# A change to a kernel

A Trainium2 kernel in Tile. Each change is traced through the code before it is run; then its result is given, and at the end why.

## The inputs

From the reference program:

~~~python
D_MODEL = 1024
BATCH = 1
SEQ = 512
DEPTH = 2
N_MIXERS = 2
N_RET = (DEPTH + 1) // 2
N_LRU = DEPTH // 2
RET_HEADS = D_MODEL // 256
RET_DK = 256
RET_DV = 2 * RET_DK
RET_QK_W = RET_HEADS * RET_DK
RET_V_W = RET_HEADS * RET_DV
RET_CHUNK = 128
ROPE_BASE = 10000.0
LRU_WIDTH = 1536
LRU_BLOCK = 256
LRU_BLOCKS = LRU_WIDTH // LRU_BLOCK
LRU_CONV = 4
LRU_C = 8.0
D_FF = ((8 * D_MODEL // 3 + 255) // 256) * 256
NORM_EPS = 1e-6
kernel_name = "hybrid_retention_rglru_sandwich"
_drawn_inputs = setup_inputs
def setup_inputs(seed: int = 0) -> dict:
    key = jax.random.key(seed)
    ks = jax.random.split(key, 16)
    f32 = jnp.float32
    def normal(k, shape, fan_in):
        return jax.random.normal(k, shape, f32) * (fan_in ** -0.5)
    x = jax.random.normal(ks[0], (BATCH, SEQ, D_MODEL), f32)
    ret_w_in = normal(ks[1], (N_RET, D_MODEL, 2 * RET_QK_W + 2 * RET_V_W), D_MODEL)
    ret_w_out = normal(ks[2], (N_RET, RET_V_W, D_MODEL), RET_V_W)
    lru_w_in = normal(ks[3], (N_LRU, D_MODEL, 2 * LRU_WIDTH), D_MODEL)
    lru_conv_w = normal(ks[4], (N_LRU, LRU_CONV, LRU_WIDTH), LRU_CONV)
    lru_conv_b = 0.01 * jax.random.normal(ks[5], (N_LRU, LRU_WIDTH), f32)
    lru_gate_w = normal(ks[6], (N_LRU, 2, LRU_BLOCKS, LRU_BLOCK, LRU_BLOCK), LRU_BLOCK)
    lru_gate_b = 0.01 * jax.random.normal(ks[7], (N_LRU, 2, LRU_BLOCKS, LRU_BLOCK), f32)
    a0 = jax.random.uniform(ks[8], (N_LRU, LRU_WIDTH), f32, minval=0.9, maxval=0.999)
    lru_a_param = jnp.log(a0) - jnp.log1p(-a0)
    lru_w_out = normal(ks[9], (N_LRU, LRU_WIDTH, D_MODEL), LRU_WIDTH)
    norm_g = 1.0 + 0.02 * jax.random.normal(ks[10], (DEPTH, 4, D_MODEL), f32)
    ffn_w_in = normal(ks[11], (DEPTH, D_MODEL, 2 * D_FF), D_MODEL)
    ffn_w_out = normal(ks[12], (DEPTH, D_FF, D_MODEL), D_FF)
    return {"x": x, "ret_w_in": ret_w_in, "ret_w_out": ret_w_out,
            "lru_w_in": lru_w_in, "lru_conv_w": lru_conv_w, "lru_conv_b": lru_conv_b,
            "lru_gate_w": lru_gate_w, "lru_gate_b": lru_gate_b, "lru_a_param": lru_a_param,
            "lru_w_out": lru_w_out, "norm_g": norm_g,
            "ffn_w_in": ffn_w_in, "ffn_w_out": ffn_w_out}
def setup_inputs(seed=0):
    import zlib
    import numpy as np
    out = dict(_drawn_inputs(seed))
    spreads = {}
    factors = {'lru_gate_b': 22.854}
    for name, (base, spread) in spreads.items():
        noise = np.random.default_rng([zlib.crc32(name.encode()), seed]).standard_normal(out[name].shape)
        drawn = base * np.exp(spread * noise) if base else spread * noise
        out[name] = __import__('jax').numpy.asarray(drawn.astype(out[name].dtype))
    for name, factor in factors.items():
        out[name] = (out[name] * factor).astype(out[name].dtype)
    return out
~~~

## The kernel

This version passes the check below.

~~~python
import heapq
from contextlib import ExitStack
import numpy as np
import concourse.bass as bass
import concourse.tile as tile
from concourse import mybir
from concourse._compat import with_exitstack
F32 = mybir.dt.float32
F32R = mybir.dt.float32r
I32 = mybir.dt.int32
AF = mybir.ActivationFunctionType
ALU = mybir.AluOpType
P = 128
S = 512
D = 1024
KD = D // P
HEADS = 4
RW = 1536
NT = RW // P
NB = 6
DFF = 2816
KF = DFF // P
EPS = 1e-6
GAMMA_L0 = -5.0
HALVES = ((0, S // 2), (S // 2, S))
FIRST = 3
LRU_ORDER = [(s[:-1], int(s[-1])) for s in "y0 y1 y2 u0 u1 lg0 u2 lg1 u3 lg2 u4 lg3 y3 u5 lg4 y4 y5 lg5".split()]
BIG = 60
WRAW = 3
WBUF = 8
AHEAD = 3
ACC = 6
NS_PER_COL = 0.4224
W_SUM = 2500
W_SUM2 = 3000
W_R = 2600
class Later:
    def __init__(self):
        self.now, self.queue, self.n = 0.0, [], 0
    def after(self, ns, fn):
        heapq.heappush(self.queue, (self.now + ns, self.n, fn))
        self.n += 1
    def seq(self, *steps):
        steps[0]()
        if len(steps) > 1:
            self.after(steps[1], lambda: self.seq(*steps[2:]))
    def pop(self):
        due, _, fn = heapq.heappop(self.queue)
        self.now = max(self.now, due)
        fn()
    def step(self, ns):
        end = self.now + ns
        while self.queue and self.queue[0][0] <= end:
            self.pop()
        self.now = end
    def until(self, cond):
        while not cond():
            self.pop()
@with_exitstack
def trunk(ctx: ExitStack, tc: tile.TileContext, t: dict):
    nc = tc.nc
    act, dve, pool, pe = nc.scalar, nc.vector, nc.gpsimd, nc.tensor
    cp = ctx.enter_context(tc.tile_pool(name="cp", bufs=1))
    bp = ctx.enter_context(tc.tile_pool(name="bp", bufs=BIG))
    wp = ctx.enter_context(tc.tile_pool(name="wp", bufs=WBUF))
    sp = ctx.enter_context(tc.tile_pool(name="sp", bufs=2))
    pp = ctx.enter_context(tc.tile_pool(name="pp", bufs=ACC, space=bass.MemoryType.PSUM))
    later = Later()
    def big(name, dt=F32):
        return bp.tile([P, S], dt, tag="big", name=name)
    def acc(name):
        return pp.tile([P, S], F32, tag="acc", name=name)
    def aux(name):
        return pp.tile([P, S], F32, tag="aux", name=name, bufs=8 - ACC)
    order, where = [], {}
    def plan(name, w, K, uses=1):
        for c in range(0, K, 4):
            n = min(4, K - c)
            where[name, c] = len(order)
            order.append([f"{name}_{c}", w[:, c:c + n].rearrange("p k m -> p (k m)"), 256 * n, uses])
    def plan_flat(name, parts):
        for c, src in enumerate(parts):
            where[name, c] = len(order)
            order.append([f"{name}_{c}", src, 1024, 1])
    raws, parts = {}, {}
    st = {"raw": 0, "split": 0, "held": 0}
    def load():
        j = st["raw"]
        nm, src, cols, _ = order[j]
        raws[j] = wp.tile([P, 1024], F32, tag="raw", name=f"wr_{nm}", bufs=WRAW)
        nc.sync.dma_start(raws[j][:, :cols], src)
        st["raw"] += 1
    def load_ahead():
        while st["raw"] < min(st["split"] + WRAW, len(order)):
            load()
    def split_next():
        j = st["split"]
        nm, _, cols, _ = order[j]
        if st["raw"] == j:
            load()
        raw = raws.pop(j)
        hi = wp.tile([P, 1024], F32R, tag="whi", name=f"wh_{nm}")
        lo = wp.tile([P, 1024], F32R, tag="wlo", name=f"wl_{nm}")
        act.copy(hi[:, :cols], raw[:, :cols])
        dve.tensor_tensor(lo[:, :cols], raw[:, :cols], hi[:, :cols].bitcast(F32), op=ALU.subtract)
        parts[j] = hi, lo
        st["split"] += 1
        st["held"] += 1
    def advance(i):
        while st["split"] <= min(i + AHEAD, len(order) - 1) and st["held"] < WBUF:
            split_next()
            load_ahead()
    class Chunk:
        def __init__(self, name, c):
            self.i = where[name, c]
        def __enter__(self):
            advance(self.i)
            return parts[self.i]
        def __exit__(self, *_):
            order[self.i][3] -= 1
            if not order[self.i][3]:
                parts.pop(self.i)
                st["held"] -= 1
            later.after(W_SPLIT, lambda: advance(self.i))
    def mm3(out, l, r, first, last):
        (lh, ll), (rh, rl) = l, r
        pe.matmul(out, lhsT=lh, rhs=rh, start=first, stop=False)
        pe.matmul(out, lhsT=lh, rhs=rl, start=False, stop=False)
        pe.matmul(out, lhsT=ll, rhs=rh, start=False, stop=last)
        later.step(3 * out.shape[-1] * NS_PER_COL)
    def products(ps, name, K, X, a, b):
        for c in range(0, K, 4):
            with Chunk(name, c) as (hi, lo):
                for m in range(2):
                    for k in range(c, min(c + 4, K)):
                        later.until(lambda: X[k] is not None)
                        o = (k - c) * 256 + m * P
                        mm3(ps[m][:, a:b], (hi[:, o:o + P], lo[:, o:o + P]),
                            (X[k][0][:, a:b], X[k][1][:, a:b]), k == 0, k == K - 1)
    def group(name, X):
        ps = [acc(f"ps_{name}_{m}") for m in range(2)]
        products(ps, name, KD, X, 0, S)
        return ps
    def joint(names, pss, K, X, a, b):
        for c in range(0, K, 4):
            with ExitStack() as es:
                ws = [es.enter_context(Chunk(n, c)) for n in names]
                for k in range(c, min(c + 4, K)):
                    later.until(lambda: X[k] is not None)
                    for ps, (hi, lo) in zip(pss, ws):
                        for m in range(2):
                            o = (k - c) * 256 + m * P
                            mm3(ps[m][:, a:b], (hi[:, o:o + P], lo[:, o:o + P]),
                                (X[k][0][:, a:b], X[k][1][:, a:b]), k == 0, k == K - 1)
    def first_groups(names, pre):
        pss = [[acc(f"ps_{n}_{m}") for m in range(2)] for n in names]
        a, b = HALVES[0]
        later.until(lambda: pre.halves[0][0] is not None)
        joint(names, pss, KD, pre.halves[0], a, b)
        pre.scale(a, b, 2500)
        a, b = HALVES[1]
        for g, (ps, n) in enumerate(zip(pss, names)):
            products(ps, n, KD, pre.halves[1], a, b)
            if g == 0:
                pre.scale(a, b, 1500)
        return pss
    def split(src, name, put, ns=1200):
        hi, lo = big(f"{name}h", F32R), big(f"{name}l", F32R)
        act.copy(hi, src)
        def low():
            dve.tensor_tensor(lo, src, hi.bitcast(F32), op=ALU.subtract)
            put((hi, lo))
        later.after(ns, low)
    ident = cp.tile([P, P], F32, name="ident")
    ones_sq = cp.tile([P, P], F32, name="ones_sq")
    ng = cp.tile([P, 8, KD], F32, name="ng")
    warm = cp.tile([P, 1], F32, name="warm")
    def rchain(ssq, a, b, n, name, then, wait=2500):
        nt = (b - a) // P
        dgs = []
        def sums():
            ps = aux(f"st_{name}_{a}")
            for i in range(nt):
                pe.matmul(ps[:, i:i + 1], lhsT=ssq[:, a + i * P:a + (i + 1) * P], rhs=ones_sq[:, 0:1], start=True, stop=True)
            m = sp.tile([P, 4], F32, tag="m", name=f"m_{name}_{a}")[:, :nt]
            y = sp.tile([P, 4], F32, tag="y", name=f"y_{name}_{a}", bufs=4)[:, :nt]
            ti = sp.tile([P, 4], I32, tag="ti", name=f"ti_{name}_{a}")[:, :nt]
            tm = sp.tile([P, 4], F32, tag="tm", name=f"tm_{name}_{a}")[:, :nt]
            dve.tensor_scalar(out=m, in0=ps[:, :nt], scalar1=1.0 / n, scalar2=EPS, op0=ALU.mult, op1=ALU.add)
            dve.tensor_scalar(out=ti, in0=m.bitcast(I32), scalar1=1, scalar2=None, op0=ALU.logical_shift_right)
            dve.tensor_scalar(out=y.bitcast(I32), in0=ti, scalar1=-1, scalar2=0x5F3759DF, op0=ALU.mult, op1=ALU.add)
            dve.tensor_scalar(out=m, in0=m, scalar1=-0.5, scalar2=None, op0=ALU.mult)
            for _ in range(3):
                dve.tensor_tensor(tm, y, y, op=ALU.mult)
                dve.tensor_tensor(tm, tm, m, op=ALU.mult)
                dve.scalar_tensor_tensor(out=y, in0=tm, scalar=1.5, in1=y, op0=ALU.add, op1=ALU.mult)
            for i in range(nt):
                dg = sp.tile([P, P], F32, tag="dg", name=f"dg_{name}_{a}_{i}", bufs=4)
                dve.tensor_scalar(out=dg, in0=ident, scalar1=y[:, i:i + 1], scalar2=None, op0=ALU.mult)
                dgs.append(dg)
            later.after(W_R, lambda: spread(y))
        def spread(y):
            pr = aux(f"rb_{name}_{a}")
            for i in range(nt):
                pe.matmul(pr[:, i * P:(i + 1) * P], lhsT=ones_sq, rhs=dgs[i], start=True, stop=True)
            then(pr, y)
        later.after(wait, sums)
    class Pre:
        def __init__(self, gi, name):
            self.gi, self.name = gi, name
            self.tiles = [None] * KD
            self.halves = [[None] * KD, [None] * KD]
            self.there = self.scaled = 0
            self.cols = {}
            self.rb = self.ssq = None
        def high(self, j, x, a, b):
            if self.tiles[j] is None:
                self.tiles[j] = big(f"X{self.name}_{j}h", F32R), big(f"X{self.name}_{j}l", F32R)
            act.activation(self.tiles[j][0][:, a:b], x[:, a:b], AF.Copy, scale=ng[:, self.gi, j:j + 1])
        def low(self, j, x, a, b):
            hi, lo = self.tiles[j]
            dve.scalar_tensor_tensor(out=lo[:, a:b], in0=x[:, a:b], scalar=ng[:, self.gi, j:j + 1],
                                     in1=hi[:, a:b].bitcast(F32), op0=ALU.mult, op1=ALU.subtract)
            for i in range(2):
                if a <= HALVES[i][0] < b:
                    self.halves[i][j] = hi, lo
        def square(self, j, x, a, b, eng):
            if self.ssq is None:
                self.ssq = big(f"pssq_{self.name}")
            if j == 0:
                act.square(self.ssq[:, a:b], x[:, a:b])
                return
            sq = big(f"psq_{self.name}_{j}_{a}")
            act.square(sq[:, a:b], x[:, a:b])
            eng.tensor_tensor(self.ssq[:, a:b], self.ssq[:, a:b], sq[:, a:b], op=ALU.add)
        def scale(self, a, b, wait):
            def then(pr, y):
                if self.rb is None:
                    self.rb = big(f"rb_{self.name}")
                act.copy(self.rb[:, a:b], pr[:, :b - a])
                for i in range((b - a) // P):
                    self.cols[a // P + i] = y[:, i:i + 1]
                self.scaled += 1
            rchain(self.ssq, a, b, D, f"pre{self.name}", then, wait)
    def out_proj(name, K, H, gi, x_src, pre, out, joined=1):
        yg = [big(f"y{name}_{j}") for j in range(KD)]
        ssq = big(f"ssq_{name}")
        xs = [None] * KD
        def tile_done(j, ps, a, b):
            act.activation(yg[j][:, a:b], ps[:, a:b], AF.Copy, scale=ng[:, gi, j:j + 1])
            if j == 0:
                act.square(ssq[:, a:b], ps[:, a:b])
            else:
                sq = big(f"sq_{name}_{j}_{a}")
                act.square(sq[:, a:b], ps[:, a:b])
                later.after(0, lambda: dve.tensor_tensor(ssq[:, a:b], ssq[:, a:b], sq[:, a:b], op=ALU.add))
        def finish(a, b):
            def then(pr, _):
                def add(j):
                    if j < KD:
                        dve.tensor_tensor(yg[j][:, a:b], yg[j][:, a:b], pr[:, :b - a], op=ALU.mult)
                    if 0 < j <= KD:
                        y = yg[j - 1]
                        dve.tensor_tensor(y[:, a:b], y[:, a:b], xs[j - 1][:, a:b], op=ALU.add)
                        nc.sync.dma_start(out[(j - 1) * P:j * P, a:b], y[:, a:b])
                        if pre is not None:
                            pre.high(j - 1, y, a, b)
                            pre.square(j - 1, y, a, b, pool)
                    if j > 1 and pre is not None:
                        pre.low(j - 2, yg[j - 2], a, b)
                    if j <= KD:
                        later.after(STEP if pre is not None else 0, lambda: add(j + 1))
                    elif pre is not None:
                        pre.there += 1
                add(0)
            rchain(ssq, a, b, D, f"post{name}", then, W_SUM if not a else W_SUM2)
        names = [f"{name}{g}" for g in range(4)]
        pss = [[acc(f"ps_{n}_{m}") for m in range(2)] for n in names[:joined]]
        joint(names[:joined], pss, K, H, 0, S)
        for g in range(3):
            if g >= joined:
                pss.append([acc(f"ps_{names[g]}_{m}") for m in range(2)])
                products(pss[g], names[g], K, H, 0, S)
            for m in range(2):
                tile_done(2 * g + m, pss[g][m], 0, S)
        for j in range(KD):
            xs[j] = big(f"xr{name}_{j}")
            pool.dma_start(xs[j], x_src[j * P:(j + 1) * P])
        for a, b in HALVES:
            ps = [acc(f"ps_{names[3]}_{m}_{a}") for m in range(2)]
            products(ps, names[3], K, H, a, b)
            for m in range(2):
                tile_done(6 + m, ps[m], a, b)
            finish(a, b)
    for h in range(HEADS):
        plan(f"q{h}", t["w_q"][h], KD)
        plan(f"k{h}", t["w_k"][h], KD)
        plan_flat(f"v{h}", [t["w_v"][h][:, 2 * c:2 * c + 2].rearrange("p k m -> p (k m)") for c in range(4)])
        for g in range(2):
            plan(f"g{h}_{g}", t["w_g"][2 * h + g], KD)
    def plan_joint(names, ws, K, uses):
        for c in range(0, K, 4):
            n = min(4, K - c)
            for name, w in zip(names, ws):
                where[name, c] = len(order)
                order.append([f"{name}_{c}", w[:, c:c + n].rearrange("p k m -> p (k m)"), 256 * n, uses])
    def plan_out(name, w, K, joined=1):
        plan_joint([f"{name}{g}" for g in range(joined)], [w[g] for g in range(joined)], K, 1)
        for g in range(joined, 4):
            plan(f"{name}{g}", w[g], K, 2 if g == 3 else 1)
    def plan_ffn(layer):
        gs = range(FIRST)
        plan_joint([f"fi{layer}_{g}" for g in gs], [t["w_fi"][layer * KF + g] for g in gs], KD, 2)
        for g in range(FIRST, KF):
            plan(f"fi{layer}_{g}", t["w_fi"][layer * KF + g], KD)
        plan_out(f"fo{layer}_", t["w_fo"][4 * layer:4 * layer + 4], KF)
    plan_out("ro", t["w_ro"], 16)
    plan_ffn(0)
    plan_joint([f"y{g}" for g in range(FIRST)], [t["w_li"][g] for g in range(FIRST)], KD, 2)
    for kind, g in LRU_ORDER[FIRST:]:
        if kind == "lg":
            plan_flat(f"lg{g}", [t["w_lg"][g]])
        else:
            plan(f"{kind}{g}", t["w_li"][g + (NB if kind == "u" else 0)], KD)
    plan_out("lo", t["w_lo"], NT, 2)
    plan_ffn(1)
    pool.memset(warm, 0.0)
    act.activation(warm, warm, AF.Silu)
    pool.memset(ones_sq, 1.0)
    act.dma_start(ng, t["norm_g"])
    pre0 = Pre(0, "r")
    x0 = [big(f"x_{j}") for j in range(KD)]
    for j in range(KD):
        act.dma_start(x0[j], t["x"][j * P:(j + 1) * P])
        if j in (0, 2, 5):
            load()
    pool.dma_start(ident, t["ident"])
    cosr, sinr = big("cosr"), big("sinr")
    cos_raw, sin_raw = big("cos_raw"), big("sin_raw")
    pool.dma_start(cos_raw, t["cos"])
    pool.dma_start(sin_raw, t["sin"])
    for j in range(KD):
        pre0.high(j, x0[j], 0, S)
        if j in (0, 3):
            advance(-AHEAD + (0 if j == 0 else 1))
        pre0.low(j, x0[j], 0, S)
    for j in range(KD):
        pre0.square(j, x0[j], 0, S, dve)
    pre0.there = 2
    X = pre0.halves[0]
    pre0.scale(0, S, 8000)
    def rope(ps, name, put):
        a, b, c, d = (big(f"{name}_{z}") for z in "abcd")
        dve.tensor_tensor(a, ps[0], cosr, op=ALU.mult)
        dve.tensor_tensor(c, ps[0], sinr, op=ALU.mult)
        dve.tensor_tensor(b, ps[1], sinr, op=ALU.mult)
        dve.tensor_tensor(d, ps[1], cosr, op=ALU.mult)
        dve.tensor_tensor(a, a, b, op=ALU.subtract)
        dve.tensor_tensor(c, c, d, op=ALU.add)
        def parts_():
            split(a, f"{name}1", lambda z: put(0, z))
            split(c, f"{name}2", lambda z: put(1, z))
        later.after(3500, parts_)
    Hr = [None] * 16
    for h in range(HEADS):
        dec = sp.tile([P, 640], F32, tag="dec", name=f"dec_{h}", bufs=1)
        pool.dma_start(dec, t["decay"][h])
        q, k = [None, None], [None, None]
        psq = group(f"q{h}", X)
        if not h:
            later.until(lambda: pre0.scaled)
            dve.tensor_tensor(cosr, cos_raw, pre0.rb, op=ALU.mult)
            dve.tensor_tensor(sinr, sin_raw, pre0.rb, op=ALU.mult)
        rb = pre0.rb
        rope(psq, f"q{h}", q.__setitem__)
        rope(group(f"k{h}", X), f"k{h}", k.__setitem__)
        pv = [acc(f"pv{h}_{i}") for i in range(4)]
        for c in range(4):
            with Chunk(f"v{h}", c) as (hi, lo):
                for i in range(4):
                    for kk in range(2):
                        kt = 2 * c + kk
                        mm3(pv[i], (X[kt][0][:, i * P:(i + 1) * P], X[kt][1][:, i * P:(i + 1) * P]),
                            (hi[:, kk * 512:(kk + 1) * 512], lo[:, kk * 512:(kk + 1) * 512]), kt == 0, kt == KD - 1)
        V = [None] * 4
        def center(pv, V, h):
            vs = [big(f"vs{h}_{i}") for i in range(4)]
            sm = sp.tile([P, 4], F32, tag="sm", name=f"sm{h}")
            nm = sp.tile([P, 4], F32, tag="nm", name=f"nm{h}")
            vh = []
            def mean():
                dve.tensor_scalar(out=nm, in0=sm, scalar1=-1.0 / 512, scalar2=None, op0=ALU.mult)
                for i in range(4):
                    vh.append(big(f"v{h}_{i}h", F32R))
                    act.activation(vh[i], vs[i], AF.Identity, bias=nm[:, i:i + 1])
            def low():
                for i in range(4):
                    vl = big(f"v{h}_{i}l", F32R)
                    dve.scalar_tensor_tensor(out=vl, in0=vs[i], scalar=nm[:, i:i + 1], in1=vh[i].bitcast(F32), op0=ALU.add, op1=ALU.subtract)
                    V[i] = vh[i], vl
            for i in range(4):
                act.activation(vs[i], pv[i], AF.Copy, scale=pre0.cols[i], accum_out=sm[:, i:i + 1])
            later.seq(lambda: None, 2800, mean, 1500, low)
        center(pv, V, h)
        later.until(lambda: None not in q + k)
        Sc = [None] * 4
        sh = [big(f"s{h}_{i}h", F32R) for i in range(3)]
        sl = [big(f"s{h}_{i}l", F32R) for i in range(3)]
        for i in range(4):
            q0 = min(i * P, 256)
            n = S - q0
            ps = acc(f"psc{h}_{i}")
            for d in range(2):
                mm3(ps[:, :n], (k[d][0][:, i * P:(i + 1) * P], k[d][1][:, i * P:(i + 1) * P]),
                    (q[d][0][:, q0:], q[d][1][:, q0:]), d == 0, d == 1)
            def weigh(i=i, q0=q0, n=n, ps=ps, Sc=Sc, dec=dec):
                sf = big(f"sf{h}_{i}")
                d0 = P + q0 - i * P
                dve.tensor_tensor(sf[:, :n], ps[:, :n], dec[:, d0:d0 + n], op=ALU.mult)
                o = 256 if i == 3 else 0
                hi, lo = sh[min(i, 2)][:, o:o + n], sl[min(i, 2)][:, o:o + n]
                def low():
                    dve.tensor_tensor(lo, sf[:, :n], hi.bitcast(F32), op=ALU.subtract)
                    Sc[i] = hi, lo, q0, n
                later.seq(lambda: None, 800, lambda: act.copy(hi, sf[:, :n]), 900, low)
            weigh()
        sg = []
        for g in range(2):
            for m, ps in enumerate(group(f"g{h}_{g}", X)):
                gr = big(f"sg{h}_{2 * g + m}")
                dve.tensor_tensor(gr, ps, rb, op=ALU.mult)
                sg.append(gr)
                later.after(700 * (m + 1), lambda gr=gr: act.activation(gr, gr, AF.Silu))
            if h == HEADS - 1:
                for i in range(6 * g, 6 * g + 6):
                    split(Hr[i], f"Hr{i}", lambda z, i=i: Hr.__setitem__(i, z))
        later.until(lambda: None not in V + Sc)
        og = [big(f"og{h}_{e}") for e in range(4)]
        ssq = big(f"ossq{h}")
        for e in range(4):
            ps = acc(f"pav{h}_{e}")
            for i in range(4):
                hi, lo, q0, n = Sc[i]
                mm3(ps[:, q0:], (V[i][0][:, e * P:(e + 1) * P], V[i][1][:, e * P:(e + 1) * P]), (hi, lo), i == 0, i == 3)
            if e == 0:
                act.square(ssq, ps)
            else:
                sq = big(f"osq{h}_{e}")
                act.square(sq, ps)
            dve.tensor_tensor(og[e], ps, sg[e], op=ALU.mult)
            if e:
                dve.tensor_tensor(ssq, ssq, sq, op=ALU.add)
        def then(pr, _, og=og, h=h):
            for e in range(4):
                i = 4 * h + e
                dve.tensor_tensor(og[e], og[e], pr, op=ALU.mult)
                if h < HEADS - 1:
                    Hr[i] = og[e]
                else:
                    split(og[e], f"Hr{i}", lambda z, i=i: Hr.__setitem__(i, z))
        rchain(ssq, 0, S, 512, f"gn{h}", then)
    spill = [t["x1"], t["x2"], t["x3"]]
    pre1 = Pre(2, "f0")
    out_proj("ro", 16, Hr, 1, t["x"], pre1, spill[0])
    def ffn(layer, pre, x_src, nxt, out, mid=None):
        X = pre.halves[0]
        H = [None] * KF
        def done(g, ps):
            gr, ur = big(f"gr{layer}_{g}"), big(f"ur{layer}_{g}")
            dve.tensor_tensor(gr, ps[0], pre.rb, op=ALU.mult)
            dve.tensor_tensor(ur, ps[1], pre.rb, op=ALU.mult)
            later.seq(lambda: None,
                      700, lambda: act.activation(gr, gr, AF.Silu),
                      1000, lambda: dve.tensor_tensor(gr, gr, ur, op=ALU.mult),
                      700, lambda: split(gr, f"Hf{layer}_{g}", lambda z: H.__setitem__(g, z)))
        pss = first_groups([f"fi{layer}_{g}" for g in range(FIRST)], pre)
        later.until(lambda: pre.scaled > 1)
        for g in range(FIRST):
            done(g, pss[g])
        for g in range(FIRST, KF):
            done(g, group(f"fi{layer}_{g}", X))
            if g == 8 and mid:
                mid()
        out_proj(f"fo{layer}_", KF, H, 4 * layer + 3, x_src, nxt, out)
    lv = cp.tile([P, 8, NT], F32, name="lv")
    n8 = cp.tile([P, NT], F32, name="n8")
    p4 = cp.tile([P, NT], F32, name="p4")
    def decay_rates():
        ab = cp.tile([P, NT], F32, name="ab")
        e = cp.tile([P, NT], F32, name="e")
        s = cp.tile([P, NT], F32, name="s")
        s2 = cp.tile([P, NT], F32, name="s2")
        ap_ = lv[:, 7]
        pool.dma_start(lv, t["lru_v"])
        def first():
            act.activation(ab, ap_, AF.Abs)
            act.activation(e, ab, AF.Exp, scale=-1.0)
        def second():
            dve.tensor_scalar(out=s, in0=e, scalar1=2.0, scalar2=None, op0=ALU.add)
            dve.reciprocal(s, s)
            dve.tensor_tensor(s, s, e, op=ALU.mult)
            dve.tensor_tensor(s2, s, s, op=ALU.mult)
            dve.tensor_scalar(out=e, in0=s2, scalar1=2.0 / 17, scalar2=2.0 / 15, op0=ALU.mult, op1=ALU.add)
            for n in (13, 11, 9, 7, 5, 3, 1):
                dve.tensor_tensor(e, e, s2, op=ALU.mult)
                dve.tensor_scalar(out=e, in0=e, scalar1=2.0 / n, scalar2=None, op0=ALU.add)
            dve.tensor_tensor(e, e, s, op=ALU.mult)
            dve.tensor_scalar(out=ab, in0=ap_, scalar1=-1.0, scalar2=0.0, op0=ALU.mult, op1=ALU.max)
            dve.tensor_tensor(e, e, ab, op=ALU.add)
            dve.tensor_scalar(out=n8, in0=e, scalar1=-8.0, scalar2=None, op0=ALU.mult)
            dve.tensor_scalar(out=p4, in0=e, scalar1=4.0, scalar2=None, op0=ALU.mult)
        later.seq(lambda: None, 5000, first, 4000, second)
    pre2 = Pre(4, "l")
    ffn(0, pre1, spill[0], pre2, spill[1], decay_rates)
    X = pre2.halves[0]
    H, GY, U, HS = [None] * NT, {}, {}, {}
    def y_branch(blk, ps):
        y = [big(f"yb{2 * blk + m}") for m in range(2)]
        for m in range(2):
            dve.tensor_tensor(y[m], ps[m], pre2.rb, op=ALU.mult)
        def gelu():
            for m in range(2):
                act.activation(y[m], y[m], AF.Gelu_apprx_tanh)
                GY[2 * blk + m] = y[m]
            if 2 * blk in HS:
                merge(blk)
        later.after(1400, gelu)
    def u_branch(blk, ps):
        ups, us = [], []
        for m in range(2):
            up = sp.tile([P, S + 3], F32, tag="up", name=f"up{2 * blk + m}")
            pool.memset(up[:, 0:3], 0.0)
            dve.tensor_tensor(up[:, 3:], ps[m], pre2.rb, op=ALU.mult)
            ups.append(up)
            us.append(big(f"u{2 * blk + m}"))
        def bias():
            for m in range(2):
                ct = 2 * blk + m
                act.activation(us[m], ups[m][:, 3:], AF.Identity, bias=lv[:, 4, ct:ct + 1], scale=lv[:, 3, ct:ct + 1])
        def conv():
            for m in range(2):
                ct = 2 * blk + m
                for w in range(3):
                    dve.scalar_tensor_tensor(out=us[m], in0=ups[m][:, w:w + S], scalar=lv[:, w, ct:ct + 1], in1=us[m], op0=ALU.mult, op1=ALU.add)
        def parts_():
            for m in range(2):
                ct = 2 * blk + m
                split(us[m], f"us{ct}", lambda z, ct=ct, u=us[m]: U.__setitem__(ct, (u, z)))
        later.seq(lambda: None, 1000, bias, 800, conv, 3500, parts_)
    def merge(blk):
        for ct in (2 * blk, 2 * blk + 1):
            y = GY[ct]
            dve.tensor_tensor(y, y, HS[ct], op=ALU.mult)
            later.after(800, lambda y=y, ct=ct: split(y, f"Hl{ct}", lambda z: H.__setitem__(ct, z)))
    def recurrence(blk):
        gates = {}
        cts = (2 * blk, 2 * blk + 1)
        later.until(lambda: all(ct in U for ct in cts))
        with Chunk(f"lg{blk}", 0) as (hi, lo):
            for gt in range(2):
                for m in range(2):
                    ps = acc(f"pg{blk}_{gt}_{m}")
                    for kk in range(2):
                        o = (kk * 2 + gt) * 256 + m * P
                        mm3(ps, (hi[:, o:o + P], lo[:, o:o + P]), U[cts[kk]][1], kk == 0, kk == 1)
                    gates[gt, m] = ps
        ps_, gates = gates, {}
        for gt in range(2):
            for m in range(2):
                gg = gates[gt, m] = big(f"gate{blk}_{gt}_{m}")
                act.activation(gg, ps_[gt, m], AF.Sigmoid, bias=lv[:, 5 + gt, cts[m]:cts[m] + 1])
        ws = [big(f"w{ct}") for ct in cts]
        for m in range(2):
            act.activation(ws[m], gates[0, m], AF.Tanh, scale=p4[:, cts[m]:cts[m] + 1])
        def exps():
            for m in range(2):
                act.activation(gates[0, m], gates[0, m], AF.Exp, scale=n8[:, cts[m]:cts[m] + 1])
            for m in range(2):
                act.activation(ws[m], ws[m], AF.Sqrt)
        def inputs():
            for m in range(2):
                dve.tensor_tensor(gates[1, m], gates[1, m], U[cts[m]][0], op=ALU.mult)
        def scan():
            for m in range(2):
                a, i, w, u = gates[0, m], gates[1, m], ws[m], U[cts[m]][0]
                dve.scalar_tensor_tensor(out=w, in0=a, scalar=1.0, in1=w, op0=ALU.add, op1=ALU.mult)
                dve.tensor_tensor(i, i, w, op=ALU.mult)
                dve.tensor_tensor_scan(u, a, i, 0.0, op0=ALU.mult, op1=ALU.add)
                HS[cts[m]] = u
            if cts[0] in GY:
                merge(blk)
        later.seq(lambda: None, 2000, inputs, 100, exps, 7500, scan)
    for kind, blk in LRU_ORDER[FIRST:]:
        if kind == "u" and blk == 0:
            pss = first_groups([f"y{g}" for g in range(FIRST)], pre2)
            later.until(lambda: pre2.scaled > 1)
            for g in range(FIRST):
                y_branch(g, pss[g])
        if kind == "y":
            y_branch(blk, group(f"y{blk}", X))
        elif kind == "u":
            u_branch(blk, group(f"u{blk}", X))
        else:
            recurrence(blk)
    pre3 = Pre(6, "f1")
    out_proj("lo", NT, H, 5, spill[1], pre3, spill[2], 2)
    ffn(1, pre3, spill[2], None, t["out"])
    later.until(lambda: not later.queue)
STEP = 1050
W_SPLIT = 1800
W_P = 2500
def _tiles(w, groups):
    K, M = w.shape
    return np.ascontiguousarray(w.reshape(K // P, P, groups, M // groups).transpose(2, 1, 0, 3))
def _cols(v):
    v = np.asarray(v)
    return np.ascontiguousarray(np.moveaxis(v.reshape(*v.shape[:-1], -1, P), -1, 0))
def kernel(x, ret_w_in, ret_w_out, lru_w_in, lru_conv_w, lru_conv_b, lru_gate_w, lru_gate_b, lru_a_param, lru_w_out, norm_g, ffn_w_in, ffn_w_out):
    import concourse.bacc as bacc
    from concourse.bass_utils import run_bass_kernel_spmd
    f = np.float32
    inv = f(1.0) / (f(10000.0) ** (np.arange(P, dtype=f) / f(P)))
    ang = np.arange(S, dtype=f)[None, :] * inv[:, None]
    lg = np.log1p(-np.exp2(f(GAMMA_L0) - np.arange(HEADS, dtype=f))).astype(np.float64)
    rel = np.arange(640)[None, :] - P - np.arange(P)[:, None]
    decay = np.where(rel >= 0, np.exp(np.maximum(rel, 0)[None] * lg[:, None, None]) / 16.0, 0.0).astype(f)
    wi = np.asarray(ret_w_in)[0]
    fi = np.asarray(ffn_w_in).reshape(2, KD, P, 2, KF, P).transpose(0, 4, 2, 1, 3, 5)
    fo = np.asarray(ffn_w_out)
    lgw = np.asarray(lru_gate_w)[0].reshape(2, NB, 2, P, 256).transpose(1, 3, 2, 0, 4)
    arrays = {
        "x": np.asarray(x)[0].T,
        "w_q": _tiles(wi[:, :1024], 4),
        "w_k": _tiles(wi[:, 1024:2048], 4),
        "w_v": _tiles(wi[:, 2048:4096], 4),
        "w_g": _tiles(wi[:, 4096:], 8),
        "w_ro": _tiles(np.asarray(ret_w_out)[0], 4),
        "w_fi": fi.reshape(2 * KF, P, KD, 256),
        "w_fo": np.concatenate([_tiles(fo[0], 4), _tiles(fo[1], 4)]),
        "w_li": _tiles(np.asarray(lru_w_in)[0], 12),
        "w_lg": lgw.reshape(NB, P, 1024),
        "w_lo": _tiles(np.asarray(lru_w_out)[0], 4),
        "norm_g": _cols(np.asarray(norm_g).reshape(8, D)),
        "lru_v": np.concatenate([_cols(np.asarray(lru_conv_w)[0]), _cols(lru_conv_b), _cols(np.asarray(lru_gate_b)[0].reshape(2, RW)), _cols(lru_a_param)], axis=1),
        "cos": np.cos(ang),
        "sin": np.sin(ang),
        "decay": decay,
        "ident": np.eye(P, dtype=f),
    }
    nc = bacc.Bacc("TRN2", target_bir_lowering=False, num_devices=1)
    ins, t = {}, {}
    for name, a in arrays.items():
        a = np.ascontiguousarray(a)
        ins[f"in_{name}"] = a
        t[name] = nc.dram_tensor(f"in_{name}", a.shape, F32, kind="ExternalInput").ap()
    t["out"] = nc.dram_tensor("out_x", (D, S), F32, kind="ExternalOutput").ap()
    with tile.TileContext(nc) as tc:
        with tc.tile_pool(name="dp", bufs=1, space=bass.MemoryType.DRAM) as dp:
            for i in range(1, 4):
                t[f"x{i}"] = dp.tile([D, S], F32, name=f"x{i}")
            with tc.manual_schedule():
                trunk(tc, t)
    r = run_bass_kernel_spmd(nc, [ins], core_ids=[0])
    return np.ascontiguousarray(r.results[0]["out_x"].T)[None]
~~~

## The check

Each version is built for the chip and then run in the instruction-level simulator with its race detector on. The run must end, and the outputs must be finite and agree with the reference within bounds. A version can fail by a data race, a semaphore race, a deadlock, NaN or inf, wrong values, a read of memory that it has not written, or a refusal by the build. The simulator fills memory that was never written with NaN and refuses most reads of bytes that still belong to an earlier tile. Tile gives a tile its slot at its first write; tiles of one tag take their slots in the order in which the code first writes them, while other ready work may be reordered; a deadlock over slots is found when the kernel is built.

## Change 1, to the kernel above

~~~diff
--- before.py
+++ after.py
@@ -24,7 +24,7 @@
 GAMMA_L0 = -5.0
 HALVES = ((0, S // 2), (S // 2, S))
 FIRST = 3
-LRU_ORDER = [(s[:-1], int(s[-1])) for s in "y0 y1 y2 u0 u1 lg0 u2 lg1 u3 lg2 u4 lg3 y3 u5 lg4 y4 y5 lg5".split()]
+LRU_ORDER = [(s[:-1], int(s[-1])) for s in "u0 u1 y0 y1 lg0 u2 y2 lg1 u3 y3 lg2 u4 y4 lg3 u5 lg4 y5 lg5".split()]
 BIG = 60
 WRAW = 3
 WBUF = 8
@@ -106,6 +106,18 @@
         parts[j] = hi, lo
         st["split"] += 1
         st["held"] += 1
+    def load_parts(j):
+        raws[j] = wp.tile([P, 1024], F32, tag="raw", name=f"wr_{order[j][0]}", bufs=WRAW)
+        parts[j] = (wp.tile([P, 1024], F32R, tag="whi", name=f"wh_{order[j][0]}"),
+                    wp.tile([P, 1024], F32R, tag="wlo", name=f"wl_{order[j][0]}"))
+        for z in ("raw", "split", "held"):
+            st[z] += 1
+    def load_part(j, k):
+        nc.sync.dma_start(raws[j][:, k * 256:(k + 1) * 256], order[j][1][:, k * 256:(k + 1) * 256])
+    def split_part(j, k):
+        raw, hi, lo = (z[:, k * 256:(k + 1) * 256] for z in (raws[j], *parts[j]))
+        act.copy(hi, raw)
+        dve.tensor_tensor(lo, raw, hi.bitcast(F32), op=ALU.subtract)
     def advance(i):
         while st["split"] <= min(i + AHEAD, len(order) - 1) and st["held"] < WBUF:
             split_next()
@@ -316,7 +328,7 @@
         plan_out(f"fo{layer}_", t["w_fo"][4 * layer:4 * layer + 4], KF)
     plan_out("ro", t["w_ro"], 16)
     plan_ffn(0)
-    plan_joint([f"y{g}" for g in range(FIRST)], [t["w_li"][g] for g in range(FIRST)], KD, 2)
+    plan_joint([f"{kind}{g}" for kind, g in LRU_ORDER[:FIRST]], [t["w_li"][g + (NB if kind == "u" else 0)] for kind, g in LRU_ORDER[:FIRST]], KD, 2)
     for kind, g in LRU_ORDER[FIRST:]:
         if kind == "lg":
             plan_flat(f"lg{g}", [t["w_lg"][g]])
@@ -325,25 +337,28 @@
     plan_out("lo", t["w_lo"], NT, 2)
     plan_ffn(1)
     pool.memset(warm, 0.0)
-    act.activation(warm, warm, AF.Silu)
     pool.memset(ones_sq, 1.0)
-    act.dma_start(ng, t["norm_g"])
     pre0 = Pre(0, "r")
+    cosr, sinr = big("cosr"), big("sinr")
+    dec0 = sp.tile([P, 640], F32, tag="dec", name="dec_0", bufs=1)
+    nc.sync.dma_start(ng, t["norm_g"])
     x0 = [big(f"x_{j}") for j in range(KD)]
     for j in range(KD):
-        act.dma_start(x0[j], t["x"][j * P:(j + 1) * P])
-        if j in (0, 2, 5):
-            load()
-    pool.dma_start(ident, t["ident"])
-    cosr, sinr = big("cosr"), big("sinr")
-    cos_raw, sin_raw = big("cos_raw"), big("sin_raw")
-    pool.dma_start(cos_raw, t["cos"])
-    pool.dma_start(sin_raw, t["sin"])
+        nc.sync.dma_start(x0[j], t["x"][j * P:(j + 1) * P])
+        if j % 4 == 0:
+            load_parts(j // 4)
+        load_part(j // 4, j % 4)
+    act.activation(warm, warm, AF.Silu)
     for j in range(KD):
         pre0.high(j, x0[j], 0, S)
-        if j in (0, 3):
-            advance(-AHEAD + (0 if j == 0 else 1))
+        split_part(j // 4, j % 4)
         pre0.low(j, x0[j], 0, S)
+    load_ahead()
+    cos_raw, sin_raw = big("cos_raw"), big("sin_raw")
+    nc.sync.dma_start(cos_raw, t["cos"])
+    nc.sync.dma_start(sin_raw, t["sin"])
+    nc.sync.dma_start(ident, t["ident"])
+    nc.sync.dma_start(dec0, t["decay"][0])
     for j in range(KD):
         pre0.square(j, x0[j], 0, S, dve)
     pre0.there = 2
@@ -363,8 +378,11 @@
         later.after(3500, parts_)
     Hr = [None] * 16
     for h in range(HEADS):
-        dec = sp.tile([P, 640], F32, tag="dec", name=f"dec_{h}", bufs=1)
-        pool.dma_start(dec, t["decay"][h])
+        if h:
+            dec = sp.tile([P, 640], F32, tag="dec", name=f"dec_{h}", bufs=1)
+            pool.dma_start(dec, t["decay"][h])
+        else:
+            dec = dec0
         q, k = [None, None], [None, None]
         psq = group(f"q{h}", X)
         if not h:
@@ -538,9 +556,9 @@
                 ct = 2 * blk + m
                 act.activation(us[m], ups[m][:, 3:], AF.Identity, bias=lv[:, 4, ct:ct + 1], scale=lv[:, 3, ct:ct + 1])
         def conv():
-            for m in range(2):
-                ct = 2 * blk + m
-                for w in range(3):
+            for w in range(3):
+                for m in range(2):
+                    ct = 2 * blk + m
                     dve.scalar_tensor_tensor(out=us[m], in0=ups[m][:, w:w + S], scalar=lv[:, w, ct:ct + 1], in1=us[m], op0=ALU.mult, op1=ALU.add)
         def parts_():
             for m in range(2):
@@ -582,26 +600,26 @@
                 dve.tensor_tensor(gates[1, m], gates[1, m], U[cts[m]][0], op=ALU.mult)
         def scan():
             for m in range(2):
-                a, i, w, u = gates[0, m], gates[1, m], ws[m], U[cts[m]][0]
-                dve.scalar_tensor_tensor(out=w, in0=a, scalar=1.0, in1=w, op0=ALU.add, op1=ALU.mult)
-                dve.tensor_tensor(i, i, w, op=ALU.mult)
-                dve.tensor_tensor_scan(u, a, i, 0.0, op0=ALU.mult, op1=ALU.add)
-                HS[cts[m]] = u
+                dve.scalar_tensor_tensor(out=ws[m], in0=gates[0, m], scalar=1.0, in1=ws[m], op0=ALU.add, op1=ALU.mult)
+            for m in range(2):
+                dve.tensor_tensor(gates[1, m], gates[1, m], ws[m], op=ALU.mult)
+            for m in range(2):
+                u = HS[cts[m]] = U[cts[m]][0]
+                dve.tensor_tensor_scan(u, gates[0, m], gates[1, m], 0.0, op0=ALU.mult, op1=ALU.add)
             if cts[0] in GY:
                 merge(blk)
         later.seq(lambda: None, 2000, inputs, 100, exps, 7500, scan)
+    def branch(kind, blk, ps):
+        (y_branch if kind == "y" else u_branch)(blk, ps)
+    pss = first_groups([f"{kind}{blk}" for kind, blk in LRU_ORDER[:FIRST]], pre2)
+    later.until(lambda: pre2.scaled > 1)
+    for (kind, blk), ps in zip(LRU_ORDER, pss):
+        branch(kind, blk, ps)
     for kind, blk in LRU_ORDER[FIRST:]:
-        if kind == "u" and blk == 0:
-            pss = first_groups([f"y{g}" for g in range(FIRST)], pre2)
-            later.until(lambda: pre2.scaled > 1)
-            for g in range(FIRST):
-                y_branch(g, pss[g])
-        if kind == "y":
-            y_branch(blk, group(f"y{blk}", X))
-        elif kind == "u":
-            u_branch(blk, group(f"u{blk}", X))
+        if kind == "lg":
+            recurrence(blk)
         else:
-            recurrence(blk)
+            branch(kind, blk, group(f"{kind}{blk}", X))
     pre3 = Pre(6, "f1")
     out_proj("lo", NT, H, 5, spill[1], pre3, spill[2], 2)
     ffn(1, pre3, spill[2], None, t["out"])
~~~

### Trace

**Step 1. The hunks, in order.**
- `LRU_ORDER` now starts `u0 u1 y0`, and the remaining 15 entries are permuted.
- `load_parts`, `load_part` and `split_part` fill the `raw`, `whi` and `wlo` tiles in four 256-column pieces and bump `st`.
- `plan_joint` takes its names and weights from `LRU_ORDER[:FIRST]`.
- Startup: `ng`, `x0`, `cos_raw`, `sin_raw`, `ident` and a new `dec0` (tag `dec`, bufs 1) go over `nc.sync`. The `warm` Silu moves below the `ng`, `x0` and weight-piece DMA issues.
- Head loop: `dec` is `dec0` for h=0.
- `conv`: w becomes the outer loop, m the inner.
- `scan`: three m loops instead of one.
- The dispatch loop: `branch` is called on three finished groups, then on the rest. It touches tags `acc`, `big` and `up`.

**Step 2. Weight order and indices.** The string has u0..u5, y0..y5 and lg0..lg5, 18 entries in all. The joint plan is u0_0, u1_0, y0_0, u0_4, u1_4, y0_4 with uses 2. `w_li` index `g + NB` gives 6 and 7 for u0 and u1, and 0 for y0, all inside 12 groups. `first_groups` uses the same three names: once in `joint`, once in `products`, so each count reaches zero. The later plan and the later calls both walk `LRU_ORDER[FIRST:]`. At most six chunks are held by the joint pass against `WBUF = 8`, so the weight ring has room for the two that follow.

**Step 3. The pieces at startup.** At j=0, `load_parts(0)` sets raw=split=held=1; at j=4, `load_parts(1)` sets them to 2. Does each piece get written before it is read? `load_part(j // 4, j % 4)` covers pieces 0..3 of chunks 0 and 1, that is columns 0..1023. `split_part` then reads the same columns. Both chunks belong to q0 and have 1024 columns, so no piece runs past the source. `load_ahead()` then loads chunks 2, 3 and 4, because `min(st["split"] + WRAW, ...)` is 5. Chunk 3 needs raw slot 0 and chunk 4 needs slot 1 of `bufs=WRAW`; the splits that free them are already emitted and depend only on earlier DMAs. `where["q0", 0]` and `where["q0", 4]` are 0 and 1, and `parts` holds both. The first `Chunk` therefore finds its pair.

**Step 4. Moved reads at startup.** `ng` is loaded before `pre0.high` reads it. `ident` is loaded before `pre0.scale` queues `sums`, whose diagonal build reads it. `cos_raw` and `sin_raw` are loaded before head 0. `cosr` and `sinr` are only named early; their first writes remain after `pre0.scaled`. `warm` is memset before the Silu. The DMAs are plain fp32 copies, and the Trainium skill's DMA page allows a plain copy from SP; none of them casts. The `big` count here is 8 x, 16 parts, 2 raw tables, 1 ssq and 7 squares: 34 of 60.

**Step 5. `dec0`.** There is one slot of tag `dec`. `dec_1` is written at h=1. The readers of `dec0` are in `weigh`, which is called directly in the score loop, so they are emitted before head 0 ends. That slot comes free in order.

**Step 6. `conv` and `scan`.** For each m the three taps still accumulate into `us[m]` in the order w=0,1,2, with the same operands. In `scan`, each m still runs w, then i, then the scan; tiles of m=0 and m=1 are distinct. `HS[cts[m]]` names the tile that the scan writes, and `merge` is called only afterwards. Exactly one of `gelu` and `scan` sees the other's dictionary filled, because both set their own before testing. Values are unchanged.

**Step 7. Back-to-back branches.** The new lines are
`for (kind, blk), ps in zip(LRU_ORDER, pss): branch(kind, blk, ps)`.
They run u_branch(0), u_branch(1), y_branch(0). What separates the first two? `branch` calls no `mm3`, no `later.step` and no `later.until`, so the clock of `Later` stays still and nothing queued is popped.

u_branch(0) emits, for m=0 and 1, `sp.tile([P, S + 3], F32, tag="up", ...)`, the memset of columns 0..2, and the DVE product into `up[:, 3:]`. Pool `sp` has bufs=2 and this call has no override. up0 takes slot 0 and up1 takes slot 1. Their readers, `bias` (after 1000) and `conv` (after a further 800), are only queued.

u_branch(1) follows at the same time. `pool.memset(up[:, 0:3], 0.0)` for up2 is a first write and needs a slot. Both slots belong to up0 and up1, whose last readers are the conv instructions `in0=ups[m][:, w:w + S]`, not yet emitted. The code then emits the DVE product into up2, the pair for up3, and y_branch(0). Only in the next `group("y1", X)` does `later.step` release `bias` and then `conv` of block 0.

**Step 8. Is that a cycle?** The trunk is traced inside `with tc.manual_schedule():`, so the emission order is taken as the schedule. On DVE, the product into up2 stands before the conv of up0. The product needs up2's slot; the slot needs up0's release; the release needs conv of up0; conv stands behind the product on DVE. The Trainium skill's PSUM page gives VectorE a strict FIFO queue, so the engine cannot pass the blocked product. The cycle closes.

Was this separation present before? There, `u_branch(0, ...)` and `u_branch(1, group("u1", X))` had the 16 `mm3` calls of group u1 between them. Each steps 3·512·0.4224 ≈ 649 ns, about 10,380 ns in all, well past 1800. `bias` and `conv` of block 0 came out first. The old first trio was y0 y1 y2, which uses no `up` tile. The removed spacing is what the two slots relied on.

**Step 9. Could reordering rescue it?** If ready work could move ahead of the blocked first write, `bias` and `conv` of block 0 would qualify, since `us` tiles and `lv` are available. The printed lines do not show how `manual_schedule` treats that; its name and the hand-kept times of `Later` point to code order. This is the one uncertainty.

**Step 10. Later u blocks.** u2, u3, u4 and u5 each come from a `group` call that advances more than 10,000 ns, with `lg` or `y` work besides, so their `up` pairs are read out before the next pair is written. Only the u0/u1 pair is affected.

**Step 11. Weighing.** Startup, weight planning, `dec0`, `conv` and `scan` show no fault. The `up` tag needs four live tiles with two slots at the first LRU trio, before the reads that would free any. The forecast is a slot deadlock, found while the kernel is built, at up2's first write.

Verdict before the run: it deadlocks (chance of passing: 9 in 100).

### Result

The version deadlocked.

~~~text
DeadlockException: Deadlock detected!
Tile up2_6874 (needed by I-6875, InstMemset from kernel.py::550) is waiting for a slot of tag 'up' of pool 'sp' (bufs=2); all of that tag's slots are held by up0_6866, up1_6870.
Tile wr_y2_4_6892 (needed by I-6893, InstDMACopy from kernel.py::91) is waiting for a slot of tag 'raw' of pool 'wp' (bufs=3); all of that tag's slots are held by wr_u2_0_6531, wr_u2_4_6537, wr_y2_0_6840.
If the tiles on a line above must be live at the same time, raise bufs= for their tag or give some of them another tag.
  line 675, in kernel: with tile.TileContext(nc) as tc:
~~~

## Trying a fix

Steps 7 and 8 found this fault: up2_6874, first written by memset I-6875, waits on up0_6866 and up1_6870, bufs=2. The wr_y2_4_6892 line follows, because the split of wr_u2_0_6531 stands behind the blocked DVE product. The repair must emit block 0's conv before block 1's memset.

~~~diff
--- before.py
+++ after.py
@@ -616,4 +616,5 @@
     for (kind, blk), ps in zip(LRU_ORDER, pss):
         branch(kind, blk, ps)
+        later.step(2000)
     for kind, blk in LRU_ORDER[FIRST:]:
         if kind == "lg":
~~~

Block 0's bias is due at 1000 and its conv at 1800, so a step of 2000 emits both before up2 asks for a slot. No tile is added. The step also brings forward queued work, and delays the release of the later PSUM accumulators, on which none of those queued steps depends. A shortage of big tiles later in the new order, hidden so far, is the main remaining risk. Chance of passing: 87 in 100.

The patched version passed the check.

The run confirms that the patched version builds and passes; it was not run on a chip. The patch cures the fault and keeps every part of the change. By the code, only the step after `u0` is needed for this fault (not run alone): those after `u1` and `y0` add order, and block 1's product now stands behind block 0's `conv`. "The repair must emit" is too strong: four `up` slots would also break this cycle, if space allows (not run).

## Why change 1 failed

A tile gets its slot at its first write, and a slot comes free only after the last use of the tile that holds it. With instructions taken in the code's order, that use must not stand behind a write that needs the slot. Here the blocked product into up2 and the `conv` that would free the slot both stand in VectorE's in-order queue. Before the change, the 16 `mm3` calls of `group("u1", X)` advanced the clock by about 10,380 ns between the two `u_branch` calls, against the 1800 that `conv` needs.

On a chip. The build stops while the instructions are being ordered, so no program exists and nothing reaches a chip.

The trace in hindsight. The forecast of a deadlock was right. Steps 7 and 8 decided it, and they hold. Step 9 left open how `manual_schedule` treats ready work; the result settles that block 0's `conv` was not moved ahead to free a slot. The trace did not foresee the message's `raw` line, which is likely a consequence and changes nothing in the cause. The pass of the patched version shows no further fault behind the first, and agrees with step 10 on the later u blocks.

To carry over. When a change calls a tile-allocating helper twice with no clock advance between, in code that queues the readers for later, count the tag's live tiles against `bufs` in emission order, and check which removed work used to emit those readers.
